# A change to a kernel

A Trainium2 kernel in raw Bass. Each change is traced through the code before it is run; then its result is given, and at the end why.

## The inputs

From the reference program:

~~~python
D_MODEL = 1024
BATCH = 1
SEQ = 512
DEPTH = 1
CHUNK = 64
Q_BLOCK = 128
ROPE_THETA = 10000.0
NORM_EPS = 1e-6
DA_HEADS = 4
DA_QK_DIM = 64
DA_V_DIM = 2 * DA_QK_DIM
DA_WIDTH = DA_HEADS * DA_V_DIM
HG_HEADS = 4
HG_DIM = 128
HG_WIDTH = HG_HEADS * HG_DIM
RW_HEADS = 8
RW_DIM = 64
RW_WIDTH = RW_HEADS * RW_DIM
RW_DECAY_LORA = 64
RW_A_LORA = 64
RW_V_LORA = 32
RW_GATE_LORA = 128
RW_GN_EPS = 64e-5
RW_COLS = (RW_WIDTH, RW_WIDTH, RW_WIDTH, RW_DECAY_LORA, RW_A_LORA, RW_GATE_LORA)
RW_SHIFT_WIDTH = sum(RW_COLS)
RW_SPLIT_IDX = tuple(np.cumsum(RW_COLS)[:-1].tolist())
N_BRANCHES = 3
FFN_HIDDEN = -(-8 * D_MODEL // (3 * 256)) * 256
ADA_WIDTH = 6 * D_MODEL
COL_SIZES = (
    2 * DA_HEADS * DA_QK_DIM, 2 * DA_HEADS * DA_QK_DIM, DA_WIDTH,
    HG_WIDTH, HG_WIDTH, HG_WIDTH, HG_WIDTH,
    RW_SHIFT_WIDTH,
    N_BRANCHES * D_MODEL,
)
IN_COLS = sum(COL_SIZES)
SPLIT_IDX = tuple(np.cumsum(COL_SIZES)[:-1].tolist())
~~~

The reference program's inputs, by name, type and shape:

~~~text
x: float32 [1, 512, 1024]
c: float32 [1, 1024]
positions: int32 [1, 512]
ada_w: float32 [1, 1024, 6144]
ada_b: float32 [1, 6144]
norm_mix_w: float32 [1, 1024]
norm_ffn_w: float32 [1, 1024]
w_in: float32 [1, 1024, 8448]
da_lambda: float32 [1, 4, 64]
da_subln_w: float32 [1, 128]
hg_lb: float32 [1, 512]
hg_norm_w: float32 [1, 128]
rw_mu: float32 [1, 1792]
rw_w0: float32 [1, 512]
rw_w2: float32 [1, 64, 512]
rw_a0: float32 [1, 512]
rw_a2: float32 [1, 64, 512]
rw_g2: float32 [1, 128, 512]
rw_k_k: float32 [1, 512]
rw_k_a: float32 [1, 512]
rw_r_k: float32 [1, 8, 64]
rw_gn_w: float32 [1, 512]
rw_gn_b: float32 [1, 512]
rw_v0: float32 [0, 512]
rw_v1: float32 [0, 512, 32]
rw_v2: float32 [0, 32, 512]
w_branch_a: float32 [1, 512, 1024]
w_branch_b: float32 [1, 512, 1024]
w_branch_c: float32 [1, 512, 1024]
w_out: float32 [1, 1024, 1024]
ffn_w_in: float32 [1, 1024, 5632]
ffn_w_out: float32 [1, 2816, 1024]
final_norm_w: float32 [1024]
~~~

## The kernel

This version passes the check below. Parts that the changes do not touch are left out, as marked.

~~~python
from contextlib import ExitStack
import concourse.bass as bass
from concourse import mybir
F32 = mybir.dt.float32
F32R = mybir.dt.float32r
U8 = mybir.dt.uint8
I32 = mybir.dt.int32
ALU = mybir.AluOpType
ACT = mybir.ActivationFunctionType
AX_X = mybir.AxisListType.X
P = 128
D = 1024
T = 512
KC = D // P
TB = T // P
# ... lines 16 to 47 left out
def early_parts():
    parts = []
    for u in range(N_EARLY):
        if E_RW <= u < E_RW + 8:
            parts.append((u // 2, u, 0, "rw", True, True))
        else:
            parts += [(u // 2, u, 4 * half, "h", half == 0, half == 1) for half in range(2)]
    return parts
# ... lines 56 to 58 left out
        end = total + sum(n for _, n in places)
# ... lines 60 to 64 left out
def panels_before(part):
    parts = early_parts()
    return parts[part][0] if part < len(parts) else N_EARLY // 2
ADA = (0, 4, 1, 5, 2, 6, 3, 7) + tuple(range(12, 20)) + tuple(range(8, 12)) + tuple(range(20, 24))
# ... lines 69 to 74 left out
def panel_stream(w_in, ada_w, wbr, w_out, f_in, f_out):
    def stationary(w, col, kc=KC):
        return w.rearrange("(k p) n -> p k n", p=P)[:, 0:kc, col:col + 256]
    def moving(w, half, col):
        return w.rearrange("(k p) n -> p k n", p=P)[:, 4 * half:4 * half + 4, col:col + 512]
    first = [("first", stationary(ada_w, 256 * n)) for n in ADA[:8]]
    late = [("ada", stationary(ada_w, 256 * n)) for n in ADA[8:]]
    rw = [("w", stationary(w_in, RW_U + 256 * n)) for n in range(7)]
    out = first[:2] + rw[:1] + first[2:4] + rw[1:2] + first[4:]
# ... lines 84 to 120 left out
        self.used, self.next = n, 0
    def add(self, *name, bank=None):
        if bank is None:
            bank = self.next
            self.next = (bank + 1) % self.used
        self.of[name] = (bank, self.count[bank])
        self.count[bank] += 1
def bank_plan():
    b = Banks()
    b.add("vectors")
# ... lines 131 to 137 stand in the diff
        b.add("h", 0, 2 * q)
        b.add("h", 0, 2 * q + 1)
        if q:
            b.add("ada", q)
            b.add("ada", 4 + q)
    for n in range(4):
        b.add("rw", n, bank=4 + n)
    b.rotate(8)
    late = list(ADA[8:])
    parts = early_parts()
    stretch_end = [0] + [stretch(place)[1] for place in ("rw end", "hg end", "da end")]
    def early(number):
        for part in parts[stretch_end[number]:stretch_end[number + 1]]:
            if part[4]:
                b.add("early", part[1], bank=7 if number == 2 else 6 + part[1] % 2)
    def late_ada(bank=None):
        if late:
            b.add("ada", late.pop(0), bank=bank)
# ... lines 156 to 189 left out
        last = c == PAIRS - 1
# ... lines 191 to 223 left out
    for tb in range(TB):
# ... lines 225 to 240 left out
    for tb in range(TB):
# ... lines 242 to 262 left out
        for tb in range(TB):
            b.add("out", n, tb)
    for kc in range(KC):
# ... lines 266 to 268 left out
    for kc in range(KC):
# ... lines 270 to 277 left out
    for tb in range(TB):
# ... lines 279 to 295 left out
def build(nc, x, ada_w, w_in, wba, wbb, wbc, w_out, f_in, f_out, w2, a2, g2,
# ... lines 297 to 299 left out
    with ExitStack() as ctx:
# ... lines 301 to 306 left out
        hhi = sb("hhi", [P, KC, T], F32R)
        h_place.append(nc.sbuf_base)
        hlo = sb("hlo", [P, KC, T], F32R)
# ... lines 310 to 313 left out
        ca = sb("ca", [P, KC])
        small = sb("small", [P, 160])
        ada_cols = sb("ada_cols", [P, 48])
        gmul = sb("gmul", [P, 2, KC])
        gate_row = sb("gate_row", [P, 2, D])
        ada_acc = sb("ada_acc", [P, 2, 2, 256])
# ... lines 320 to 330 left out
        x_in = at("x_in", 0, [P, TB, D])
        x_norm = at("x_norm", 16, [P, TB, D])
        h_tmp = at("h_tmp", 32, [P, 2, T])
        ca_wide = at("ca_wide", 44, [P, KC, 32])
        cond = [at(f"cond{n}", 48 + 8 * n, [P, KC, 256]) for n in range(COND)]
# ... lines 336 to 400 left out
        mg_hi = at("mg_hi", 60, [P, KC, T], F32R)
        mg_lo = at("mg_lo", 76, [P, KC, T], F32R)
# ... lines 403 to 410 left out
        d_lo = at("d_lo", 68, [P, 4, T], F32R)
        f_tmp = at("f_tmp", 76, [P, 2, T])
        final_row = at("final_row", 92, [P, D])
        y = at("y", 16, [P, TB, D])
        psum = [ctx.enter_context(nc.psum_tensor(f"bank{b}", [P, T], F32)) for b in range(BANKS)]
        bank_full = [ctx.enter_context(nc.semaphore(f"bank{b}_full")) for b in range(BANKS)]
        bank_free = [ctx.enter_context(nc.semaphore(f"bank{b}_free")) for b in range(BANKS)]
        raw_loaded = [ctx.enter_context(nc.semaphore(f"raw{s}_loaded")) for s in range(RAW)]
        def sem(name):
            return ctx.enter_context(nc.semaphore(name))
# ... lines 421 to 427 stand in the diff
        s_c_act = sem("c_act")
        s_constants_in = sem("constants_in")
        s_cos_sin = sem("cos_sin")
        s_d_hi = sem("d_hi")
        s_d_lo = sem("d_lo")
        s_da_hi = sem("da_hi")
        s_da_lo = sem("da_lo")
        s_da_out = sem("da_out")
        s_da_p = sem("da_p")
        s_da_rstd = sem("da_rstd")
# ... lines 438 to 464 left out
        s_hg_split = sem("hg_split")
        s_hg_sq = sem("hg_sq")
        s_lam_dot = sem("lam_dot")
        s_lam_exp = sem("lam_exp")
        s_lambda_in = sem("lambda_in")
        s_lora_in = sem("lora_in")
        s_masks = sem("masks")
        s_masks_in = sem("masks_in")
        s_max = sem("max")
        s_merged = sem("merged")
        s_mg_hi = sem("mg_hi")
        s_mg_sum = sem("mg_sum")
        s_normed = sem("normed")
        s_panel_hi = sem("panel_hi")
        s_panel_taken = sem("panel_taken")
        s_panel_used = sem("panel_used")
        s_positions_in = sem("positions_in")
        s_roped = sem("roped")
        s_rw_e_bk = sem("rw_e_bk")
        s_rw_e_r = sem("rw_e_r")
        s_rw_factor = sem("rw_factor")
        s_rw_recip = sem("rw_recip")
        s_rw_hi = sem("rw_hi")
        s_rw_k_k = sem("rw_k_k")
        s_rw_kk2 = sem("rw_kk2")
        s_rw_lora = sem("rw_lora")
# ... lines 491 to 511 left out
        s_x_in = [sem(f"x_in{tb}") for tb in range(TB)]
# ... lines 513 to 516 left out
        def up(semaphore):
            counts[semaphore.name] = counts.get(semaphore.name, 0) + 1
            return counts[semaphore.name]
        def bank_of(*use):
            return psum[plan.of[use][0]]
        def full(*use):
            bank, k = plan.of[use]
            return bank_full[bank], k + 1
        def free_sem(*use):
            return bank_free[plan.of[use][0]]
        def freed(*use):
            bank, k = plan.of[use]
            return bank_free[bank], k + 1
        weights = [n for n, (kind, _) in enumerate(panels) if kind == "w"]
        ends = panel_ends()
        assert len(ends) == len(weights)
        slots, freed_by = panel_slots()
        last_hi, last_lo = (tile[:, 0:4, :].rearrange("p k t -> p (k t)") for tile in (hhi, hlo))
        hi_slots = [whi[:, 0, :], whi[:, 1, :], spare_hi[:, :], last_hi]
        lo_slots = [wlo[:, 0, :], wlo[:, 1, :], spare_lo[:, :], last_lo]
        first_at = [i for i, (kind, _) in enumerate(panels) if kind == "first"]
        streamed = [i for i, (kind, _) in enumerate(panels) if kind != "first"]
        def taken_by(i):
            return streamed.index(i) + 1
# ... lines 541 to 550 stand in the diff
                eng.wait_ge(*full(*what))
            else:
                eng.wait_ge({"panel used": s_panel_used, "down k": s_down_k}[kind], what)
        def ada_slot(n):
            return ADA.index(n) % 2
        def loaded(eng, n):
            if n in first_at:
                f = first_at.index(n)
                eng.wait_ge(s_cond_in[f], 16)
                return cond[f % COND][:, :, :].rearrange("p k n -> p (k n)")
            place, uses = raw_place(n)
            eng.wait_ge(raw_loaded[place], 16 * uses)
            a, cols = panels[n][1].shape[1:]
            return raw[:, place, 0:a * cols]
# ... lines 565 to 571 left out
        def second_ring(n):
            return h_tmp2[:, n % 2, 256 * (n // KC):256 * (n // KC) + 256]
        def second_half(tile, n):
            return tile[:, n % KC, 256 * (n // KC):256 * (n // KC) + 256]
# ... lines 576 to 582 left out
        SS, RSTD, OM_MU, OM_KA, BLAST, HLAST, MX, RS, LR, NLAM, SUBW, NB, SUM, FAC = (
            0, 4, 8, 22, 42, 74, 90, 96, 98, 100, 101, 104, 110, 116)
        def col(k, n=1):
            return small[:, k:k + n]
# ... lines 587 to 597 left out
            return ap.rearrange("p (c t) -> p c t", t=64)
        block = ctx.enter_context(nc.Block())
        @block.sync
        def _(sp):
            sp.dma_start(vrow[:, :], vecs).then_inc(s_vectors_in, 16)
            sp.dma_start(cst[:, 0:N_FIRST], consts[:, 0:N_FIRST]).then_inc(s_constants_in, 16)
            for tb in range(TB):
                sp.dma_start(x_in[:, tb, :], x[tb * P:tb * P + P, :]).then_inc(s_x_in[tb], 16)
            for n, (kind, src) in enumerate(panels):
                if kind == "first":
# ... lines 608 to 613 stand in the diff
                if taken_by(n) > RAW:
                    sp.wait_ge(s_panel_taken, taken_by(n) - RAW)
                a, cols = src.shape[1:]
                dst = raw[:, place, 0:a * cols].rearrange("p (a n) -> p a n", a=a)
# ... lines 618 to 625 stand in the diff
                pool.dma_start(gate_row[:, g, :], gate_b[3 * D * g + 2 * D:3 * D * g + 3 * D].rearrange(
                    "(a n) -> a n", a=1).to_broadcast([P, D])).then_inc(s_gate_bias_in, 16)
            gate_bias(0)
            pool.dma_start(lora_w[0:64, 0, :], w2).then_inc(s_lora_in, 16)
            pool.dma_start(lora_w[64:128, 0, :], a2).then_inc(s_lora_in, 16)
            pool.dma_start(lora_w[:, 1, :], g2).then_inc(s_lora_in, 16)
            pool.wait_ge(s_masks_in, 16)
            nc.gpsimd.tensor_copy(lev64[:, :, :], lev_f32[:, :, :]).then_inc(s_masks, 1)
            pool.wait_ge(s_masks, up(s_masks))
            pool.wait_ge(s_rw_state, 1)
# ... lines 636 to 673 left out
        def _(act):
            do = nc.scalar.activation
            split_next = [0]
            def split_hi():
# ... lines 678 to 681 left out
                src = loaded(act, weights[m])
                if freed_by[m] is not None:
                    slot_released(act, freed_by[m])
                elif m == len(weights) - 1:
                    act.wait_ge(*full("ffn", FFN // 256 - 1, 1, 1))
                do(hi_slots[slots[m]][:, 0:src.shape[1]], src, ACT.Copy).then_inc(s_panel_hi, 1)
                act.wait_ge(s_panel_hi, up(s_panel_hi))
            evicted = [0]
            def early(place):
                for part in early_parts()[:stretch(place)[1]]:
# ... lines 692 to 698 left out
                    do(stage[:, u % 2, :], bank_of("early", u)[:, :], ACT.Copy).then_inc(free_sem("early", u), 1)
# ... lines 700 to 703 left out
            def norm_root(k, tb, src, dst):
# ... lines 705 to 707 left out
                    act.wait_ge(s_x_in[tb], 16)
                do(dst[:, tb, :], src[:, tb, :], ACT.Square, accum_out=col(SS + tb)).then_inc(s_act_step, 1)
                act.wait_ge(s_act_step, up(s_act_step))
                do(col(RSTD + tb), col(SS + tb), ACT.Sqrt, scale=1.0 / D, bias=cst[:, C_EPS:C_EPS + 1])\
                    .then_inc(s_rms, 1)
                act.wait_ge(s_rms, up(s_rms))
            def norm_scaled(k, tb, src, dst):
                act.wait_ge(s_rstd, TB * k + tb + 1)
                do(dst[:, tb, :], src[:, tb, :], ACT.Copy, scale=col(RSTD + tb)).then_inc(s_normed, 1)
                act.wait_ge(s_normed, up(s_normed))
# ... lines 718 to 729 stand in the diff
                if kc >= 2:
                    act.wait_ge(s_h_lo, kc - 1)
                do(h_tmp[:, kc % 2, :], bank_of("h", 0, kc)[:, :], ACT.Identity, scale=gmul[:, 0, kc:kc + 1],
                   bias=ada_cols[:, kc:kc + 1]).then_inc(free_sem("h", 0, kc), 1)
                act.wait_ge(*freed("h", 0, kc))
                do(hhi[:, kc, :], h_tmp[:, kc % 2, :], ACT.Copy).then_inc(s_h_hi, 1)
                act.wait_ge(s_h_hi, up(s_h_hi))
            def second_h(n):
                q, kc = divmod(n, KC)
                if second_by_act(n):
                    act.wait_ge(s_gmul, 5)
                    act.wait_ge(*full("h", 1, q, kc))
                    if n >= 2:
                        act.wait_ge(s_h_lo, 8 + n - 1)
                    do(second_ring(n), bank_of("h", 1, q, kc)[:, 0:256], ACT.Identity, scale=gmul[:, 1, kc:kc + 1],
                       bias=ada_cols[:, 24 + kc:24 + kc + 1]).then_inc(free_sem("h", 1, q, kc), 1)
                act.wait_ge(*freed("h", 1, q, kc))
                do(second_half(hhi, n), second_ring(n), ACT.Copy).then_inc(s_h_hi, 1)
                act.wait_ge(s_h_hi, up(s_h_hi))
            act.wait_ge(*freed("vectors"))
            do(ca[:, :], vc[:, V_C:V_C + KC], ACT.Silu).then_inc(s_c_act, 1)
            act.wait_ge(s_c_act, up(s_c_act))
# ... lines 752 to 769 stand in the diff
                if n:
                    split_hi()
                for b in (2 * n, 2 * n + 1):
                    act.wait_ge(*full("rw", b))
                    ps = bank_of("rw", b)
                    if b >= 2:
                        act.wait_ge(*freed("rw", b - 2))
                    elif b == 0:
                        act.wait_ge(s_u_prev_zero, 1)
                    do(u_prev[:, b % 2, 1:T + 1], ps[:, :], ACT.Copy, scale=vc[:, V_MU + b:V_MU + b + 1])\
# ... lines 780 to 806 left out
            do(shifted[:, :, 1:65], chunks(cum), ACT.Exp, scale=-DECAY).then_inc(s_rw_e_r, 1)
            act.wait_ge(s_rw_e_r, up(s_rw_e_r))
            do(col(FAC, 32), chunks(cum)[:, :, 63], ACT.Exp, scale=-DECAY).then_inc(s_rw_factor, 1)
            act.wait_ge(s_rw_factor, up(s_rw_factor))
            do(cum[:, :, :], cum[:, :, :], ACT.Exp, scale=DECAY).then_inc(s_rw_e_bk, 1)
# ... lines 812 to 814 left out
            def take_values(n):
                act.wait_ge(*full("rw v", n))
                ps = bank_of("rw v", n)
                do(UV[n % 2][0][HALF[0], :], ps[HALF[0], :], ACT.Copy).then_inc(s_rw_values, 1)
                act.wait_ge(s_rw_values, up(s_rw_values))
                do(UV[n % 2][1][HALF[1], :], ps[HALF[1], :], ACT.Copy).then_inc(free_sem("rw v", n), 1)
                act.wait_ge(*freed("rw v", n))
            def take_first(n):
                for g in range(2):
                    act.wait_ge(*full("rw n", n, g))
                    ps = bank_of("rw n", n, g)
                    do(LX[:, 4 * g:4 * g + 4, :], by_chunk(ps[:, 0:256]), ACT.Copy, scale=-1.0)\
                        .then_inc(free_sem("rw n", n, g), 1)
                    act.wait_ge(*freed("rw n", n, g))
            def take_t(n, i):
                act.wait_ge(*full("rw t", n, i))
                do(LX[:, :, :], by_chunk(bank_of("rw t", n, i)[:, :]), ACT.Copy).then_inc(free_sem("rw t", n, i), 1)
                act.wait_ge(*freed("rw t", n, i))
            def take_keys(c, ab):
                act.wait_ge(*full("rw kb", c, ab))
                do(KBtok[ab][:, :], bank_of("rw kb", c, ab)[:, :], ACT.Copy).then_inc(free_sem("rw kb", c, ab), 1)
                act.wait_ge(*freed("rw kb", c, ab))
            def take_r(c, ab):
                new = HALF[1 - ab]
                for g in range(2):
                    act.wait_ge(*full("rw r", c, ab, g))
                    ps = bank_of("rw r", c, ab, g)
                    do(rhs_u[new, g, :], ps[new, 0:256], ACT.Copy, scale=-1.0).then_inc(free_sem("rw r", c, ab, g), 1)
                    act.wait_ge(*freed("rw r", c, ab, g))
            def take_u(c, ab):
                new = HALF[1 - ab]
                act.wait_ge(*full("rw u", c, ab))
                do(UV[c % 2][ab][new, :], bank_of("rw u", c, ab)[new, :], ACT.Copy).then_inc(free_sem("rw u", c, ab), 1)
                act.wait_ge(*freed("rw u", c, ab))
            def take_o(c):
                act.wait_ge(*full("rw o", c))
                do(AR[:, :, 2 * c:2 * c + 2, 0, :], bank_of("rw o", c)[:, :].rearrange("p (h s t) -> p h s t", h=4, s=2),
                   ACT.Copy).then_inc(free_sem("rw o", c), 1)
# ... lines 853 to 860 left out
            for c in range(PAIRS - 1):
                if c == 2:
                    act.wait_ge(s_lam_dot, 2)
                    do(col(LR, 2), col(LR, 2), ACT.Exp).then_inc(s_lam_exp, 1)
# ... lines 865 to 902 left out
            for c in range(4):
                act.wait_ge(*full("rw var", c))
                ps = bank_of("rw var", c)
                do(epi[:, c, :], ps[:, :], ACT.Ln, scale=1.0 / 64, bias=cst[:, C_GEPS:C_GEPS + 1])\
                    .then_inc(free_sem("rw var", c), 1)
                act.wait_ge(*freed("rw var", c))
            do(epi[:, :, :], epi[:, :, :], ACT.Exp, scale=-0.5).then_inc(s_rw_rstd, 1)
# ... lines 910 to 913 left out
            do(oc_hi[:, :, :], epi2[:, :, :], ACT.Copy).then_inc(s_rw_hi, 1)
# ... lines 915 to 921 left out
            do(q_lev[:, :, :], q_lev[:, :, :], ACT.Exp, scale=-1.0).then_inc(s_act_step, 1)
# ... lines 923 to 929 left out
            for tb in range(TB):
                act.wait_ge(*full("hg v", tb))
                ps = bank_of("hg v", tb)
                do(Hv[:, tb, :], ps[:, :], ACT.Copy).then_inc(free_sem("hg v", tb), 1)
# ... lines 934 to 942 left out
            for i in range(LEVELS):
# ... lines 944 to 951 left out
                for h, c in [divmod(n, TB - 1) for n in range(2 * i - 2, 2 * i)] if i else ():
                    toks = slice(c * P, c * P + P)
                    do(Hk[:, h, toks], U[:, h, toks], ACT.Exp, bias=col(BLAST + TB * h + c)).then_inc(s_hg_e_left, 1)
# ... lines 955 to 960 left out
            for ab, rows in enumerate(HALF):
                do(ST[rows, :, :, 64 * ab:64 * ab + 64], near[rows, :, :, :], ACT.Copy).then_inc(s_hg_near, 1)
                act.wait_ge(s_hg_near, up(s_hg_near))
            do(ST[HALF[1], :, :, 0:64].rearrange("p c h t -> p (c h) t"),
               bcast(cst[HALF[1], C_ONES:C_ONES + 64].unsqueeze(1), 64, 16, 64), ACT.Copy, scale=0.0).then_inc(s_hg_near, 1)
            act.wait_ge(s_hg_near, up(s_hg_near))
            for half in range(2):
                act.wait_ge(*full("hg x", half))
                ps = bank_of("hg x", half)
                do(ST[HALF[0], 2 * half:2 * half + 2, :, 64:128], ps[HALF[0], :].rearrange("p (c h t) -> p c h t", c=2, h=4),
                   ACT.Copy).then_inc(free_sem("hg x", half), 1)
# ... lines 972 to 974 left out
            for c in range(TB - 1):
                act.wait_ge(*full("hg tok", c))
                do(k_tok[:, c, :], bank_of("hg tok", c)[:, :], ACT.Copy).then_inc(free_sem("hg tok", c), 1)
# ... lines 978 to 980 left out
            for c in range(TB):
# ... lines 982 to 985 left out
                do(q_lev[:, :, c * P:c * P + P], ps[:, :].rearrange("p (h t) -> p h t", h=4), ACT.Copy)\
# ... lines 987 to 992 left out
            for h in range(4):
                act.wait_ge(*full("hg ss", h))
                ps = bank_of("hg ss", h)
                do(Z[:, h, :], ps[:, :], ACT.Ln, scale=1.0 / P, bias=cst[:, C_EPS:C_EPS + 1])\
# ... lines 997 to 999 left out
            do(Z[:, :, :], Z[:, :, :], ACT.Exp, scale=-0.5).then_inc(s_hg_rstd, 1)
# ... lines 1001 to 1003 left out
            for h in range(4):
                do(ob_hi[:, h, :], q_lev[:, h, :], ACT.Copy).then_inc(s_hg_hi, 1)
# ... lines 1006 to 1008 left out
            for tb in range(TB):
                act.wait_ge(*full("da v", tb))
                ps = bank_of("da v", tb)
                do(v_tok[:, tb, :], ps[:, :], ACT.Copy).then_inc(free_sem("da v", tb), 1)
                act.wait_ge(*freed("da v", tb))
            early(("da", 0))
            for t_ in range(4 * TB + 5):
                n = (t_ % TB + 1) * P
                h = t_ // 4 - 1
                if t_ < 4 * TB:
                    for m in range(2):
# ... lines 1020 to 1023 left out
                        do(prob[:, t_ % 3, m, 0:n], ps[:, 0:n], ACT.Exp, scale=0.125, bias=col(NB + 2 * (t_ % 3) + m),
                           accum_out=col(SUM + 2 * (t_ % 3) + m)).then_inc(free_sem("da s", t_, m), 1)
                        act.wait_ge(*freed("da s", t_, m))
                if 1 <= t_ <= 4 * TB:
# ... lines 1028 to 1030 left out
                    do(probT[(t_ - 1) % 2][:, 0:n], ps[:, 0:n], ACT.Copy).then_inc(free_sem("da pt", t_ - 1), 1)
# ... lines 1032 to 1034 left out
                if h >= 0 and t_ % 4 == 1:
# ... lines 1036 to 1039 left out
                    do(att[:, :], ps[:, :], ACT.Copy).then_inc(free_sem("da o", h), 1)
# ... lines 1041 to 1043 left out
                elif h >= 0 and t_ % 4 == 2:
                    act.wait_ge(*full("da ss", h))
                    ps = bank_of("da ss", h)
                    do(att2[:, :], ps[:, :], ACT.Ln, scale=1.0 / P, bias=cst[:, C_EPS:C_EPS + 1])\
                        .then_inc(free_sem("da ss", h), 1)
                    act.wait_ge(*freed("da ss", h))
                    do(att2[:, :], att2[:, :], ACT.Exp, scale=-0.5).then_inc(s_da_rstd, 1)
                    act.wait_ge(s_da_rstd, up(s_da_rstd))
                h = t_ // 4 - 2
                if h >= 0 and t_ % 4 == 0:
                    act.wait_ge(s_da_out, h + 1)
                    do(oa_hi[:, h, :], att[:, :], ACT.Copy).then_inc(s_da_hi, 1)
# ... lines 1056 to 1063 left out
            for j in range(4):
# ... lines 1065 to 1068 left out
                for m in range(2):
                    act.wait_ge(s_mg_sum, 2 * j + m + 1)
                    do(mg_hi[:, 2 * j + m, :], mg[:, m, :], ACT.Copy).then_inc(s_mg_hi, 1)
# ... lines 1072 to 1077 left out
            for n in range(2 * KC):
                if n == 4:
                    norm(1, 2, x1, x1_norm)
                elif n == 8:
# ... lines 1082 to 1097 left out
            for j in range(FFN // 256):
                for k in range(2):
# ... lines 1100 to 1102 left out
                    do(d_hi[:, kk % 4, :], hid[:, kk, :], ACT.Copy).then_inc(s_d_hi, 1)
                    act.wait_ge(s_d_hi, up(s_d_hi))
                split_hi()
            for tb in range(TB):
                act.wait_ge(s_x2_ready, 2 * tb + 2)
                do(y[:, tb, :], x1[:, tb, :], ACT.Square, accum_out=col(SS + tb)).then_inc(s_act_step, 1)
                act.wait_ge(s_act_step, up(s_act_step))
                do(col(RSTD + tb), col(SS + tb), ACT.Sqrt, scale=1.0 / D, bias=cst[:, C_EPS:C_EPS + 1])\
# ... lines 1111 to 1114 left out
        def _(dve):
# ... lines 1116 to 1119 left out
            def stt(out_, a, s_, b, op0, op1):
                return v.scalar_tensor_tensor(out=out_, in0=a, scalar=s_, in1=b, op0=op0, op1=op1)
            def ts(out_, a, s1, op0, s2=None, op1=None):
                if op1 is None:
                    return v.tensor_scalar(out_, a, s1, None, op0)
                return v.tensor_scalar(out_, a, s1, s2, op0, op1)
            def ada_sum(n, i):
                src = loaded(dve, i).rearrange("p (k n) -> p k n", k=KC)
                if ADA.index(n) >= 2:
                    dve.wait_ge(*full("ada", ADA[ADA.index(n) - 2]))
                for k in range(KC):
                    acc = ada_acc[:, ada_slot(n), k % 2, :]
                    if k < 2:
                        ts(acc, src[:, k, :], ca[:, k:k + 1], ALU.mult).then_inc(s_ada_step, 1)
                        step = up(s_ada_step)
                    elif k < KC - 1:
                        dve.wait_ge(s_ada_step, step - 1)
                        stt(acc, src[:, k, :], ca[:, k:k + 1], acc, ALU.mult, ALU.add).then_inc(s_ada_step, 1)
# ... lines 1138 to 1146 stand in the diff
                section = n // 4
                if section in (2, 5):
                    dve.wait_ge(s_gate_bias_in, 16 * (1 + section // 3))
                    row = gate_row[:, section // 3, (n % 4) * 256:(n % 4) * 256 + 256]
                    tt(row, ps[:, 0:256], row, ALU.add).then_inc(free_sem("ada", n), 1)
                    dve.wait_ge(*freed("ada", n))
                else:
                    tt(ada_cols[:, 2 * n:2 * n + 2], ps[:, 0:2], vc[:, V_ADAB + 2 * n:V_ADAB + 2 * n + 2], ALU.add)\
                        .then_inc(free_sem("ada", n), 1)
                    dve.wait_ge(*freed("ada", n))
            def take_panel():
# ... lines 1158 to 1162 left out
                src = loaded(dve, i)
                dve.wait_ge(s_panel_hi, m + 1)
                n = src.shape[1]
                tt(lo_slots[slots[m]][:, 0:n], src, hi_slots[slots[m]][:, 0:n].bitcast(F32), ALU.subtract)\
                    .then_inc(s_panel_taken, 1)
                dve.wait_ge(s_panel_taken, up(s_panel_taken))
                while i + 1 < len(panels) and panels[i + 1][0] == "ada":
                    i += 1
                    late_sum(i)
            def late_sum(i):
                ada_sum(ADA[8 + taken[0]], i)
# ... lines 1174 to 1177 left out
            def row_rstd(k, tb):
                dve.wait_ge(s_rms, TB * k + tb + 1)
                v.reciprocal(col(RSTD + tb), col(RSTD + tb)).then_inc(s_rstd, 1)
                dve.wait_ge(s_rstd, up(s_rstd))
            def norm_scale(k, first, last):
                weight = V_NF if k else V_NM
                stt(gmul[:, k, first:last], ada_cols[:, 24 * k + 8 + first:24 * k + 8 + last], 1.0,
                    vc[:, weight + first:weight + last], ALU.add, ALU.mult).then_inc(s_gmul, 1)
# ... lines 1186 to 1190 left out
            def second_scaled(n):
                q, kc = divmod(n, KC)
                if n < 2 * KC and not second_by_act(n):
# ... lines 1194 to 1196 left out
                    ts(second_ring(n), bank_of("h", 1, q, kc)[:, 0:256], gmul[:, 1, kc:kc + 1], ALU.mult,
# ... lines 1198 to 1209 left out
            ts(col(OM_MU, 14), vc[:, V_MU:V_MU + 14], -1.0, ALU.mult, 1.0, ALU.add).then_inc(s_dve_step, 1)
            dve.wait_ge(s_dve_step, up(s_dve_step))
            ts(col(OM_KA, 4), vc[:, V_KA:V_KA + 4], -1.0, ALU.mult, 1.0, ALU.add).then_inc(s_dve_step, 1)
            dve.wait_ge(s_dve_step, up(s_dve_step))
            ts(col(SUBW), vc[:, V_SUB:V_SUB + 1], 1.0 - LAM_INIT, ALU.mult).then_inc(s_dve_step, 1)
            dve.wait_ge(s_dve_step, up(s_dve_step))
            dve.wait_ge(s_c_act, 1)
            v.tensor_copy(ca_wide[:, :, 0:1], ca[:, :].unsqueeze(2)).then_inc(s_ca_wide, 1)
            dve.wait_ge(s_ca_wide, up(s_ca_wide))
            def conditioned(q):
                ada_out(q)
                ada_out(4 + q)
# ... lines 1222 to 1240 stand in the diff
            v.memset(u_prev[:, :, 0:1], 0.0).then_inc(s_u_prev_zero, 1)
            dve.wait_ge(s_u_prev_zero, up(s_u_prev_zero))
            first_low(6)
            first_low(7)
            dve.wait_ge(s_constants_late, 16)
            dve.wait_ge(s_masks, 1)
            for n in range(7):
                if n:
                    take_panel()
                for b in (2 * n, 2 * n + 1):
# ... lines 1251 to 1254 left out
                    stt(dst, ps[:, :], col(OM_MU + b), u_prev[:, b % 2, 0:T], ALU.mult, ALU.add)\
                        .then_inc(free_sem("rw", b), 1)
                    dve.wait_ge(*freed("rw", b))
                for k in range(sum(LATE_WITH[:n]), sum(LATE_WITH[:n + 1])):
                    ada_out(ADA[8 + k])
            for c in range(4):
                ts(A[:, c, :], K[:, c, :], vc[:, V_KK + c:V_KK + c + 1], ALU.mult).then_inc(s_rw_k_k, 1)
# ... lines 1262 to 1276 left out
            ts(bonus[:, :], bank_of("rw kk")[0:8, :], 1e-24, ALU.max).then_inc(free_sem("rw kk"), 1)
            dve.wait_ge(*freed("rw kk"))
            early("rw kn")
            for c in range(4):
                dve.wait_ge(*freed("rw a", c))
                ts(kfac[:, c, :], B[:, c, :], vc[:, V_KA + c:V_KA + c + 1], ALU.mult, col(OM_KA + c), ALU.add)\
# ... lines 1283 to 1289 left out
            for c in range(4):
                stt(decay[:, c, :], R[:, c, :], vc[:, V_RK + c:V_RK + c + 1], K[:, c, :], ALU.mult, ALU.mult)\
# ... lines 1292 to 1314 left out
            for src, place in ((K, 0), (B, 1)):
                for ab in range(2):
                    tt(keys[:, :, ab, place ^ ab, :], pairs(src)[:, :, ab, :], pairs(cum)[:, :, ab, :], ALU.mult)\
# ... lines 1318 to 1328 left out
            def angles(x_):
                dst = ang[:, x_, :]
                if x_:
# ... lines 1332 to 1334 left out
                    ts(ang[:, 2, :], ang[:, 2, :], cst[:, C_FREQ:C_FREQ + 1], ALU.mult).then_inc(s_dve_step, 1)
                    dve.wait_ge(s_dve_step, up(s_dve_step))
                ts(turns[:, :], ang[:, 2, :], 1.0 / TWO_PI, ALU.mult, 0.0 if x_ else 0.25, ALU.add)\
                    .then_inc(s_dve_step, 1)
                dve.wait_ge(s_dve_step, up(s_dve_step))
                ts(turns[:, :], turns[:, :], ROUND, ALU.add).then_inc(s_dve_step, 1)
                dve.wait_ge(s_dve_step, up(s_dve_step))
                ts(turns[:, :], turns[:, :], ROUND, ALU.subtract).then_inc(s_dve_step, 1)
                dve.wait_ge(s_dve_step, up(s_dve_step))
                stt(dst, turns[:, :], -TURN[0], ang[:, 2, :], ALU.mult, ALU.add).then_inc(s_dve_step, 1)
                dve.wait_ge(s_dve_step, up(s_dve_step))
                stt(dst, turns[:, :], -TURN[1], dst, ALU.mult, ALU.add).then_inc(s_dve_step, 1)
                dve.wait_ge(s_dve_step, up(s_dve_step))
                stt(dst, turns[:, :], -TURN[2], dst, ALU.mult, ALU.add).then_inc(s_dve_step, 1)
                dve.wait_ge(s_dve_step, up(s_dve_step))
                ts(dst, dst, 0.0 if x_ else TWO_PI / 4, ALU.add).then_inc(s_dve_step, 1)
                dve.wait_ge(s_dve_step, up(s_dve_step))
                ts(dst, dst, 3.1415925, ALU.min, -3.1415925, ALU.max).then_inc(s_angles, 1)
                dve.wait_ge(s_angles, up(s_angles))
            id8 = bcast(cst[:, C_ID64:C_ID64 + 64].unsqueeze(1), P, 8, 64)
            fac = col(FAC, 32).rearrange("p (a c) -> p a c", c=8)
# ... lines 1356 to 1400 left out
            for c in range(PAIRS - 1):
# ... lines 1402 to 1404 left out
                elif c == 1:
                    angles(0)
                    dve.wait_ge(s_lambda_in, 16)
                    for x_ in range(2):
# ... lines 1409 to 1411 left out
                        v.reduce_sum(col(LR + x_), pair[:, 0, :], AX_X).then_inc(s_lam_dot, 1)
# ... lines 1413 to 1424 left out
            stt(col(NLAM), col(LR + 1), -LAM_INIT, col(LR), ALU.add, ALU.subtract).then_inc(s_dve_step, 1)
# ... lines 1426 to 1433 left out
            for k in range(2):
                ada_out(ADA[18 + k])
            early("rw mean")
            dve.wait_ge(*freed("rw o", PAIRS - 1))
            for c in range(4):
                dve.wait_ge(*full("rw mean", c))
                ps = bank_of("rw mean", c)
                stt(o_rows(c), by_chunk(ps[:, :]), -1.0 / 64, o_rows(c), ALU.mult, ALU.add).then_inc(free_sem("rw mean", c), 1)
# ... lines 1442 to 1451 left out
            for c in range(4):
                ts(o_rows(c), o_rows(c), vc[:, V_GNW + c:V_GNW + c + 1], ALU.mult, vc[:, V_GNB + c:V_GNB + c + 1], ALU.add)\
# ... lines 1454 to 1470 left out
            stt(k_lev[:, :, :], Z[:, :, :], 0.0, q_lev[:, :, :], ALU.min, ALU.subtract).then_inc(s_dve_step, 1)
# ... lines 1472 to 1503 left out
            def gather(lev, row):
                mask = bcast(lev64[:, row, :].unsqueeze(1), P, 8, 64)
# ... lines 1506 to 1529 left out
            for c in range(TB - 1):
# ... lines 1531 to 1535 left out
                else:
                    for h in range(4):
                        stt(Hs[:, c + 1, h, :], Hs[:, c, h, :], col(HLAST + TB * h + c), ps[:, h * P:h * P + P], ALU.mult, ALU.add)\
# ... lines 1539 to 1550 left out
            for h in range(4):
                tt(q_lev[:, h, :], q_lev[:, h, :], Z[:, h, :], ALU.mult).then_inc(s_dve_step, 1)
                dve.wait_ge(s_dve_step, up(s_dve_step))
                stt(q_lev[:, h, :], q_lev[:, h, :], vc[:, V_HGN:V_HGN + 1], Hg[:, h, :], ALU.mult, ALU.mult)\
# ... lines 1555 to 1574 left out
            for t_ in range(4 * TB + 5):
                if t_ < 4 * TB:
                    n, nb = (t_ % TB + 1) * P, NB + 2 * (t_ % 3)
                    for m in range(2):
                        dve.wait_ge(*full("da s", t_, m))
                        v.reduce_max(col(MX + m), bank_of("da s", t_, m)[:, 0:n], AX_X).then_inc(s_dve_step, 1)
                        dve.wait_ge(s_dve_step, up(s_dve_step))
                        ts(col(nb + m), col(MX + m), -0.125, ALU.mult).then_inc(s_max, 1)
                        dve.wait_ge(s_max, up(s_max))
                if 1 <= t_ <= 4 * TB:
# ... lines 1585 to 1587 left out
                    v.reciprocal(col(RS, 2), col(SUM + 2 * r, 2)).then_inc(s_dve_step, 1)
                    dve.wait_ge(s_dve_step, up(s_dve_step))
                    tt(col(LR), col(RS + 1), col(NLAM), ALU.mult).then_inc(s_dve_step, 1)
                    dve.wait_ge(s_dve_step, up(s_dve_step))
                    p0, p1 = prob[:, r, 0, 0:n], prob[:, r, 1, 0:n]
                    ts(p0, p0, col(RS), ALU.mult).then_inc(s_dve_step, 1)
                    dve.wait_ge(s_dve_step, up(s_dve_step))
                    stt(p0, p1, col(LR), p0, ALU.mult, ALU.add).then_inc(s_da_p, 1)
# ... lines 1596 to 1599 left out
                if h >= 0 and t_ % 4 == 3:
                    dve.wait_ge(s_da_rstd, h + 1)
                    stt(att[:, :], att[:, :], col(SUBW), att2[:, :], ALU.mult, ALU.mult).then_inc(s_da_out, 1)
# ... lines 1603 to 1641 left out
            norm_scale(1, 0, KC)
# ... lines 1643 to 1661 left out
            for n in range(2 * KC):
                if n == 3:
                    row_rstd(1, 2)
                elif n == 5:
                    add_mix(1, 3)
                if n == KC - 1:
# ... lines 1668 to 1699 left out
            for tb in range(TB):
# ... lines 1701 to 1709 left out
                stt(y[:, tb, :], x1[:, tb, :], col(RSTD + tb), final_row[:, :], ALU.mult, ALU.mult)\
# ... lines 1711 to 1713 left out
        def _(pe):
# ... lines 1715 to 1718 left out
            ada_at = [i for i, (kind, _) in enumerate(panels) if kind == "ada"]
            def begin(*use):
                bank, k = plan.of[use]
                assert k == started[bank], use
                started[bank] += 1
                if k:
                    pe.wait_ge(bank_free[bank], k)
                return psum[bank]
            def end(instruction, *use):
                instruction.then_inc(bank_full[plan.of[use][0]], 1)
            def mm(out_, lhsT, rhs, start=True, stop=True):
                return t.matmul(out_, lhsT, rhs, start=start, stop=stop, skip_group_check=True)
            def next_panel():
                m = m_next[0]
                m_next[0] += 1
                pe.wait_ge(s_panel_taken, taken_by(weights[m]))
                return slots[m]
            def split3(ps, w, x_, first, last):
                mm(ps, w[0], x_[0], first, False)
# ... lines 1738 to 1748 left out
            def moving_units(xs, uses, between=None, past_block=None):
                tiles = [begin(*u) for u in uses]
                for half in range(2):
                    slot = next_panel()
                    for tb, ps in enumerate(tiles):
                        for k in range(4):
                            kk, cols_ = 4 * half + k, slice(T * k, T * k + T)
                            toks = slice(tb * P, tb * P + P)
                            last = split3(ps[:, :], (xs[0][:, kk, toks], xs[1][:, kk, toks]),
                                          (hi_slots[slot][:, cols_], lo_slots[slot][:, cols_]), kk == 0, kk == KC - 1)
                        if half:
                            end(last, *uses[tb])
                            if past_block:
                                past_block(tb)
                    if not half:
                        last.then_inc(s_panel_used, 1)
# ... lines 1765 to 1779 stand in the diff
                else:
                    for m in range(2):
                        for x_ in range(parts):
                            last = mm(ps[:, m:m + 1], acc[:, x_, P * m:P * m + P], ones[:, 0:1], x_ == 0, x_ == parts - 1)
                end(last, "ada", n)
            def late_ada():
                ada(ADA[late_next[0]])
                late_next[0] += 1
            def transposes(kcs):
                pe.wait_ge(s_normed, TB)
                for kc in kcs:
                    ps = begin("h", 0, kc)
                    for tb in range(TB):
                        last = t.transpose(ps[:, tb * P:tb * P + P], x_norm[:, tb, kc * P:kc * P + P], ident)
                    end(last, "h", 0, kc)
            def second_transposes(q, kcs):
                pe.wait_ge(s_normed, TB + 2 * q + 2)
                for kc in kcs:
                    ps = begin("h", 1, q, kc)
                    for x_ in range(2):
                        last = t.transpose(ps[:, x_ * P:x_ * P + P], x1_norm[:, 2 * q + x_, kc * P:kc * P + P], ident)
                    end(last, "h", 1, q, kc)
            early_slot = [0]
            def early(place):
                inputs = {"h": (hhi, hlo), "rw": (oc_hi, oc_lo)}
                number, at, _ = stretch(place)
                for part in range(at, at + dict(EARLY[number])[place]):
                    panel, u, k0, source, begins, ends_ = early_parts()[part]
                    if part == 0 or panels_before(part - 1) != panel:
                        early_slot[0] = next_panel()
# ... lines 1810 to 1812 left out
                    for k in range(k0, k0 + 4):
                        at_ = slice(256 * k + P * (u % 2), 256 * k + P * (u % 2) + P)
                        last = split3(ps[:, :], (hi_slots[slot][:, at_], lo_slots[slot][:, at_]),
                                      (inputs[source][0][:, k, :], inputs[source][1][:, k, :]),
                                      begins and k == k0, ends_ and k == k0 + 3)
                    if ends_:
                        end(last, "early", u)
            h_in = (hhi, hlo)
            pe.wait_ge(s_vectors_in, 16)
            pe.wait_ge(s_constants_in, 16)
# ... lines 1823 to 1835 stand in the diff
                    for m, ps in enumerate(tiles):
                        at_ = slice(256 * kc + P * m, 256 * kc + P * m + P)
                        last = split3(ps[:, :], (hi_slots[slot][:, at_], lo_slots[slot][:, at_]),
# ... lines 1839 to 1870 stand in the diff
                for m in range(2):
                    stationary_unit(slot, m, h_in, KC, "rw", 2 * n + m)
                for _ in range(LATE_WITH[n]):
                    late_ada()
            pe.wait_ge(s_constants_late, 16)
            early("rw lora")
            pe.wait_ge(s_lora_in, 48)
            pe.wait_ge(s_rw_lora, 1)
            for c in range(4):
                ps = begin("rw w", c)
# ... lines 1881 to 2203 left out
            for half in range(2):
                slot = next_panel()
                for tb, ps in enumerate(tiles):
                    for k in range(4):
# ... lines 2208 to 2210 left out
                        last = split3(ps[:, :], (mg_hi[:, kk, toks], mg_lo[:, kk, toks]),
                                      (hi_slots[slot][:, cols_], lo_slots[slot][:, cols_]), kk == 0, kk == KC - 1)
# ... lines 2213 to 2217 left out
            for tb in range(TB):
# ... lines 2219 to 2221 left out
                for kk in range(KC):
                    slot, cols_, toks = out_slots[kk // 4], slice(T * (kk % 4), T * (kk % 4) + T), slice(tb * P, tb * P + P)
                    last = split3(ps[:, :], (mg_hi[:, kk, toks], mg_lo[:, kk, toks]),
                                  (hi_slots[slot][:, cols_], lo_slots[slot][:, cols_]), kk == 0, kk == KC - 1)
# ... lines 2226 to 2228 left out
            first = [begin("ffn", 0, 0, m) for m in range(2)]
            def first_units(q, kcs):
                toks = slice(256 * q, 256 * q + 256)
                for kc in kcs:
                    pe.wait_ge(s_h_lo, 8 + 8 * q + kc + 1)
                    for m, ps in enumerate(first):
                        at_ = slice(256 * kc + P * m, 256 * kc + P * m + P)
                        last = split3(ps[:, toks], (hi_slots[slot][:, at_], lo_slots[slot][:, at_]),
                                      (hhi[:, kc, toks], hlo[:, kc, toks]), kc == 0, kc == KC - 1)
                        if q and kc == KC - 1:
                            end(last, "ffn", 0, 0, m)
            first_units(0, range(KC))
# ... lines 2241 to 2243 left out
            first_units(1, range(2, KC))
            for j in range(FFN // 256):
                for which in range(2):
                    if j or which:
                        slot = next_panel()
                        for m in range(2):
                            stationary_unit(slot, m, h_in, KC, "ffn", j, which, m)
# ... lines 2251 to 2272 left out
def constants():
# ... lines 2274 to 2290 left out
    for row in (0, 64):
        c[row, C_MA:C_MA + 64] = 1.0
        c[row, C_MB + 64:C_MB + P] = -2.0 ** 100
# ... lines 2294 to 2334 left out
~~~

## The check

Each version is built for the chip and then run in the instruction-level simulator with its race detector on. The run must end, and the outputs must be finite and agree with the reference within bounds. A version can fail by a data race, a semaphore race, a deadlock, NaN or inf, wrong values, a read of memory that it has not written, or a refusal by the build. The simulator fills memory that was never written with NaN and refuses most reads of bytes that still belong to an earlier tile.

## Change 1, to the kernel above

~~~diff
--- before.py
+++ after.py
@@ -131,7 +131,8 @@
     b.rotate(4)
     b.next = 1
     for q in range(4):
-        b.add("scale", q)
+        b.add("row", 2 * q)
+        b.add("row", 2 * q + 1)
         if q == 0:
             b.add("ada", q)
             b.add("ada", 4 + q)
@@ -421,7 +422,6 @@
         s_act_step = sem("act_step")
         s_ada_step = sem("ada_step")
         s_cond_in = [sem(f"cond_in{f}") for f in range(8)]
-        s_shift_sum = sem("shift_sum")
         s_ca_wide = sem("ca_wide")
         s_constants_late = sem("constants_late")
         s_angles = sem("angles")
@@ -541,10 +541,7 @@
         def raw_place(i):
             return streamed.index(i) % RAW, streamed.index(i) // RAW + 1
         def cond_released(eng, f):
-            if f % 2:
-                eng.wait_ge(*full("scale", f // 2))
-            else:
-                eng.wait_ge(s_shift_sum, f // 2 + 1)
+            eng.wait_ge(*full("row", f))
         def slot_released(eng, m):
             kind, what = ends[m]
             if kind == "bank":
@@ -608,6 +605,8 @@
                     f = first_at.index(n)
                     if f >= COND:
                         cond_released(sp, f - COND)
+                    elif f >= 2:
+                        sp.wait_ge(s_cond_in[f - 2], 16)
                     sp.dma_start(cond[f % COND][:, :, :], src).then_inc(s_cond_in[f], 16)
                     continue
                 place = raw_place(n)[0]
@@ -618,8 +617,7 @@
                 sp.dma_start(dst, src).then_inc(raw_loaded[place], 16)
         @block.gpsimd
         def _(pool):
-            pool.wait_ge(s_shift_sum, 4)
-            pool.wait_ge(*full("scale", 3))
+            pool.wait_ge(*full("row", 7))
             pool.dma_start(cst[:, N_FIRST:NCONST], consts[:, N_FIRST:NCONST]).then_inc(s_constants_late, 16)
             pool.dma_start(lev_f32[:, :, :], levels.rearrange("p (l c) -> p l c", c=64)).then_inc(s_masks_in, 16)
             def gate_bias(g):
@@ -718,12 +716,12 @@
             def norm(k, tb, src, dst):
                 norm_root(k, tb, src, dst)
                 norm_scaled(k, tb, src, dst)
-            def scale_row(q):
-                act.wait_ge(*full("scale", q))
-                if q:
-                    act.wait_ge(*full("ada", 4 + q - 1))
-                do(ada_acc[:, 1, 0, :], bank_of("scale", q)[:, 0:256], ACT.Copy).then_inc(free_sem("scale", q), 1)
-                act.wait_ge(*freed("scale", q))
+            def row(f):
+                act.wait_ge(*full("row", f))
+                if f >= 2:
+                    act.wait_ge(*full("ada", ADA[f - 2]))
+                do(ada_acc[:, f % 2, 0, :], bank_of("row", f)[:, 0:256], ACT.Copy).then_inc(free_sem("row", f), 1)
+                act.wait_ge(*freed("row", f))
             def first_h(kc):
                 act.wait_ge(s_gmul, kc // 2 + 1)
                 act.wait_ge(*full("h", 0, kc))
@@ -752,18 +750,19 @@
             act.wait_ge(s_constants_in, 16)
             for tb in range(TB):
                 norm_root(0, tb, x_in, x_norm)
-            for tb in range(TB):
-                norm_scaled(0, tb, x_in, x_norm)
-            scale_row(0)
+            row(0)
+            row(1)
             split_hi()
             first_h(0)
             first_h(1)
-            scale_row(1)
+            row(2)
+            row(3)
             split_hi()
             first_h(2)
             first_h(3)
             for q in range(2, 4):
-                scale_row(q)
+                row(2 * q)
+                row(2 * q + 1)
                 first_h(2 * q)
                 first_h(2 * q + 1)
             for n in range(7):
@@ -1138,9 +1137,8 @@
                         step = up(s_ada_step)
                     else:
                         dve.wait_ge(s_ada_step, step)
-                        done = s_shift_sum if n < 4 else s_panel_taken
-                        stt(acc, src[:, k, :], ca[:, k:k + 1], acc, ALU.mult, ALU.add).then_inc(done, 1)
-                        dve.wait_ge(done, up(done))
+                        stt(acc, src[:, k, :], ca[:, k:k + 1], acc, ALU.mult, ALU.add).then_inc(s_panel_taken, 1)
+                        dve.wait_ge(s_panel_taken, up(s_panel_taken))
             def ada_out(n):
                 dve.wait_ge(*full("ada", n))
                 ps = bank_of("ada", n)
@@ -1222,19 +1220,17 @@
                 norm_scale(0, 2 * q, 2 * q + 2)
             for tb in range(TB):
                 row_rstd(0, tb)
-            ada_sum(0, first_at[0])
+                ts(x_norm[:, tb, :], x_in[:, tb, :], col(RSTD + tb), ALU.mult).then_inc(s_normed, 1)
+                dve.wait_ge(s_normed, up(s_normed))
             conditioned(0)
             take_panel()
             first_low(0)
             first_low(1)
-            ada_sum(1, first_at[2])
             conditioned(1)
             take_panel()
             first_low(2)
             first_low(3)
-            ada_sum(2, first_at[4])
             conditioned(2)
-            ada_sum(3, first_at[6])
             first_low(4)
             first_low(5)
             conditioned(3)
@@ -1765,15 +1761,13 @@
                         if between:
                             between()
             def ada(n):
-                if n < 4:
-                    pe.wait_ge(s_shift_sum, n + 1)
-                elif n < 8:
-                    pe.wait_ge(*freed("scale", n - 4))
+                if n < 8:
+                    pe.wait_ge(*freed("row", ADA.index(n)))
                 else:
                     pe.wait_ge(s_panel_taken, taken_by(ada_at[ADA.index(n) - 8]))
                 ps = begin("ada", n)
                 acc = ada_acc[:, ada_slot(n), :, :]
-                parts = 1 if 4 <= n < 8 else 2
+                parts = 1 if n < 8 else 2
                 if n // 4 in (2, 5):
                     for x_ in range(2):
                         last = mm(ps[:, 0:256], ones, acc[:, x_, :], x_ == 0, x_ == 1)
@@ -1823,13 +1817,13 @@
             ps = begin("vectors")
             end(t.transpose(ps[:, 0:NVEC], vrow[:, :], cst[0:NVEC, C_ID:C_ID + NVEC]), "vectors")
             pe.wait_ge(s_ca_wide, 1)
-            def scale(q):
-                src = loaded(pe, first_at[2 * q + 1]).rearrange("p (k n) -> p k n", k=KC)
-                ps = begin("scale", q)
+            def row(f):
+                src = loaded(pe, first_at[f]).rearrange("p (k n) -> p k n", k=KC)
+                ps = begin("row", f)
                 for k in range(KC):
                     rows = slice(32 * (k % 4), 32 * (k % 4) + 32)
                     last = mm(ps[rows, 0:256], ca_wide[:, k, :], src[:, k, :], k < 4, k >= KC - 4)
-                end(last, "scale", q)
+                end(last, "row", f)
             def unit_part(slot, n, tiles, kcs):
                 for kc in kcs:
                     pe.wait_ge(s_h_lo, kc + 1)
@@ -1839,32 +1833,36 @@
                                       (hhi[:, kc, :], hlo[:, kc, :]), kc == 0, kc == KC - 1)
                         if kc == KC - 1:
                             end(last, "rw", 2 * n + m)
-            scale(0)
+            row(0)
+            row(1)
             ada(0)
             ada(4)
             transposes((0, 1))
-            scale(1)
+            units = [[begin("rw", 2 * n + m) for m in range(2)] for n in range(2)]
+            row(2)
+            row(3)
             transposes((2, 3))
             ada(1)
             ada(5)
-            units = [[begin("rw", 2 * n + m) for m in range(2)] for n in range(2)]
             first = [next_panel()]
             unit_part(first[0], 0, units[0], (0, 1))
+            row(4)
             first.append(next_panel())
             unit_part(first[1], 1, units[1], (0, 1))
-            unit_part(first[0], 0, units[0], (2, 3))
-            scale(2)
+            row(5)
             transposes((4, 5))
             ada(2)
             ada(6)
+            unit_part(first[0], 0, units[0], (2, 3))
             unit_part(first[1], 1, units[1], (2, 3))
-            scale(3)
+            row(6)
+            row(7)
             transposes((6, 7))
             ada(3)
+            ada(7)
             unit_part(first[0], 0, units[0], (4, 5))
-            ada(7)
+            unit_part(first[1], 1, units[1], (4, 5))
             unit_part(first[0], 0, units[0], (6, 7))
-            unit_part(first[1], 1, units[1], (4, 5))
             unit_part(first[1], 1, units[1], (6, 7))
             for n in range(2, 7):
                 slot = next_panel()
~~~

### Trace

1. The hunks, in order.
- `bank_plan`: four `scale` uses become eight `row` uses, in a rotation over banks 0 to 3.
- The semaphore `s_shift_sum` goes.
- `cond_released`: every release of a `cond` slot is now `full("row", f)`.
- SP queue: for f from 2 to COND-1 a wait on `s_cond_in[f - 2]` is added.
- Pool: the opening waits become `full("row", 7)`.
- ACT: `scale_row(q)` becomes `row(f)`, writing `ada_acc[:, f % 2, 0, :]`.
- ACT sequence: the four `norm_scaled(0, ...)` calls go, and eight `row` calls appear.
- DVE `ada_sum`: the last step always increments `s_panel_taken`.
- DVE sequence: the `ada_sum(0..3)` calls go. A `ts` into `x_norm` is added per tb, incrementing `s_normed` and waiting on `up(s_normed)`.
- PE `ada`: for n < 8 it waits on `freed("row", ADA.index(n))`, with one part.
- PE: `scale` becomes `row`, and the opening order changes.

2. Banks. With `rotate(4)` and `next = 1`, taking the rotation from `add`: row0 b1, row1 b2, ada0 b3, ada4 b0, h0 b1, h1 b2; row2 b3, row3 b0, h2 b1, h3 b2, ada1 b3, ada5 b0; row4 b1, row5 b2, h4 b3, h5 b0, ada2 b1, ada6 b2; row6 b3, row7 b0, h6 b1, h7 b2, ada3 b3, ada7 b0. The PE issue order is row0, row1, ada0, ada4, h0, h1, row2, row3, h2, h3, ada1, ada5, row4, row5, h4, h5, ada2, ada6, row6, row7, h6, h7, ada3, ada7. Bank by bank this is the plan's order, so `assert k == started[bank]` holds. The `rw` units take banks 4 to 7 by `bank=4 + n`, clear of the rest.

3. The row matmuls. Each writes `ps[rows, 0:256]` with rows 32·(k % 4) onward. Starts come at k = 0..3 and stops at k = 4..7. Do the four starts erase each other? The Trainium skill, page PSUM, gives the zero region as the bank times the quadrants written, so four starts in four quadrants do not interfere. All 128 partitions are written before ACT copies `[:, 0:256]`.

4. `ada_acc` slots. The order `0, 4, 1, 5, 2, 6, 3, 7` gives row f slot f % 2, and `ada_slot(n)` is `ADA.index(n) % 2`, the same slot. Row 2 overwrites slot 0 after `full("ada", ADA[0])`, that is ada0. Row 7 overwrites slot 1 after `full("ada", ADA[5])`, ada6, the former user of slot 1. PE reads after `freed("row", index)`. Only part 0 is written and `parts` is 1, so the unwritten part 1 is not read. The first late sum, index 8, waits on `full("ada", ADA[6])` and so follows the slot's reader. This closes.

5. `cond` and SP. For f >= COND the slot is refilled after PE's row f-COND has completed. For smaller f the added wait is on a DMA two earlier on the same stream, already issued, reaching 16. Neither can form a cycle by itself. The removed `s_shift_sum` waits have replacements in Pool, `cond_released` and `ada`; no printed use remains.

6. `s_panel_taken`. Previously `ada_sum` with n < 4 counted on `s_shift_sum`. Now no n < 8 reaches `ada_sum` in the printed code, so the counts met by `taken_by(i)` still hold: streamed panels only.

7. The moved normalisation. ACT runs `norm_root(0, tb, ...)`: Square writes `x_norm[:, tb, :]`, a wait on `s_act_step` follows, then Sqrt increments `s_rms`. DVE's `row_rstd(0, tb)` waits on `s_rms` at tb + 1, takes the reciprocal and waits on `s_rstd`. The new `ts` then overwrites `x_norm` and reads `x_in` and `col(RSTD + tb)`. The data order is sound, and the operands are ordinary fp32 SBUF tensors plus a `[P, 1]` scalar.

8. The number in the new wait. `dve.wait_ge(s_normed, up(s_normed))` takes its value from `counts[semaphore.name]`, a count kept by semaphore name while the kernel is being written out. Who else calls `up(s_normed)`? `norm_scaled` on ACT does: `.then_inc(s_normed, 1)` then `act.wait_ge(s_normed, up(s_normed))`. It still serves the second norm, as in `norm(1, 2, x1, x1_norm)`. PE's `pe.wait_ge(s_normed, TB + 2 * q + 2)` needs 6 and 8, so four second-norm increments are expected after the first four.

9. The order of counting. The ACT body stands before the DVE body in the file. Before the change all eight calls were ACT's, in program order: 1 to 4 for the first norm, 5 to 8 for the second. With the bodies run in file order, ACT's second norm now takes 1 to 4. DVE's first `up(s_normed)` then returns 5, followed by 6, 7 and 8. Could `counts` restart per engine? `up` has no engine key; the line creating `counts` is left out, as are any resets, and so is the code that runs the bodies.

10. DVE by hand on that order. At tb = 0, `ts` raises `s_normed` from 0 to 1, and DVE waits for 5. The other increments are DVE's own for tb = 1..3, behind this wait, and ACT's second norm. ACT reaches the second norm only after `first_h(0)`, which waits on `s_gmul >= 1`. That comes from `norm_scale` in `conditioned(0)` on DVE, behind the same wait. PE stands in `transposes((0, 1))` at `pe.wait_ge(s_normed, TB)`, needing 4 with 1 present. So `s_normed` stays at 1 for ever.

11. Does any other order escape? If the DVE body were run before ACT's, DVE would get 1 to 4 and ACT 5 to 8, and all would be right. The printed file order is sync, gpsimd, ACT, DVE, PE, so that would need bodies reordered. A per-engine restart of the counts would also give DVE 1 to 4, but ACT's second-norm waits would then be 1 to 4, already satisfied by the first norm. That would leave those waits too weak to guard the new increments.

12. Remaining places. Without step 10, the PE order would close: `next_panel` for units 0 and 1 follows `take_panel`, which follows `conditioned(0)` and `conditioned(1)`. Those need only ada0, ada4, ada1 and ada5, all issued earlier. `unit_part` (0, 1) of unit 1 needs the second panel, whose ACT split follows row 3, also issued earlier. Rows 4 and 5 come before `transposes((4, 5))`, and ACT takes them after `first_h(3)`. First-h 2 and 3 need `transposes((2, 3))` and ada1 and ada5, issued ahead of row 4. No second cycle is found.

13. Weighing. The banks, slots, matmul quadrants and DMA releases close. The one fault is that the shared trace-time count gives the early DVE wait a value that includes ACT's later increments: 5 is asked when 1 is present, on every schedule, once the bodies are written out in file order. The forecast is a hang in the first normalisation, with some room left because the running of the bodies and the creation of `counts` are not printed.

Verdict before the run: it deadlocks (chance of passing: 9 in 100).

### Result

The version deadlocked.

~~~text
DeadlockException: Deadlock detected!
simulate(): machine quiescent with 5 timeline(s) still parked — deadlock:
  Core 0: ACT waits for DVE, DVE waits for ACT.
  Core 0: ACT is stuck at I-492 (EventSemaphore, just before kernel.py:730): gmul (Sem150) is 0 and must be >= 1. DVE I-2232 (TensorScalarPtr, kernel.py:1120) would add 1, but comes 13 instructions after I-2211, where DVE is stuck; 4 more instructions would add to it.
  Core 0: DVE is stuck at I-2211 (EventSemaphore, just before kernel.py:1178): normed (Sem181) is 1 and must be >= 5. ACT I-1797 (Activation, kernel.py:714) would add 1, but comes 775 instructions after I-492, where ACT is stuck; 6 more instructions would add to it.
  Core 0: PL is stuck at I-369 (DMACopy, kernel.py:621): bank0_full (Sem100) is 2 and must be >= 6. PE I-4582 (Matmult, kernel.py:1726) would add 1, but comes 26 instructions after I-4553, where PE is stuck; 71 more instructions would add to it.
  Core 0: PE is stuck at I-4553 (EventSemaphore, just before kernel.py:1787): normed (Sem181) is 1 and must be >= 4. ACT I-1797 (Activation, kernel.py:714) would add 1, but comes 775 instructions after I-492, where ACT is stuck; 6 more instructions would add to it.
  Core 0: SP is stuck at I-177 (DMACopy, kernel.py:617): panel_taken (Sem183) is 0 and must be >= 1. DVE I-2236 (TensorTensor, kernel.py:1118) would add 1, but comes 15 instructions after I-2211, where DVE is stuck; 97 more instructions would add to it.
~~~

## Trying a fix

Steps 8 to 10 found it: DVE I-2211 asks `normed` for 5 with 1 present, because `up(s_normed)` had already counted ACT's four second-norm calls. Both `up(s_normed)` waits need totals in execution order: `tb + 1` on DVE and, so that ACT's wait is not too weak, `TB * k + tb + 1` in `norm_scaled`.

~~~diff
--- before.py
+++ after.py
@@ -713,5 +713,5 @@
                 act.wait_ge(s_rstd, TB * k + tb + 1)
                 do(dst[:, tb, :], src[:, tb, :], ACT.Copy, scale=col(RSTD + tb)).then_inc(s_normed, 1)
-                act.wait_ge(s_normed, up(s_normed))
+                act.wait_ge(s_normed, TB * k + tb + 1)
             def norm(k, tb, src, dst):
                 norm_root(k, tb, src, dst)
@@ -1222,5 +1222,5 @@
                 row_rstd(0, tb)
                 ts(x_norm[:, tb, :], x_in[:, tb, :], col(RSTD + tb), ALU.mult).then_inc(s_normed, 1)
-                dve.wait_ge(s_normed, up(s_normed))
+                dve.wait_ge(s_normed, tb + 1)
             conditioned(0)
             take_panel()
~~~

DVE now waits for 1 to 4, each reached by its own `ts`, and PE gets the 4 that `transposes` needs. ACT waits for 5 to 8 in the second norm, matching PE's 6 and 8, provided the left-out calls take `tb` in ascending order, as the `s_rstd` totals already require. The new bank and row order, which the hang kept from running to the end, could hide a second fault; its printed waits close, so a pass is likely. Chance of passing: 88 in 100.

The patched version passed the check.

The run confirms that `tb + 1` on DVE and `TB * k + tb + 1` on ACT let both norms finish and that the new row and bank order gives right values in the simulator; the patched version was not run on a chip. It cures the fault: the waits count in execution order, and no overlap or part of the change is given up. The ACT line was not tested alone. No other printed place needs mending.

## Why change 1 failed

The rule comes from the code: `up` keeps one build-time count per semaphore name, `counts[semaphore.name]`, whatever the engine. It therefore follows the order in which the bodies are written out, and a wait value taken from it is right only where it equals the total that the semaphore has reached at run time once the awaited increment has run.

Before the change ACT made all eight increments in its own order, so count and order agreed.

A chip would hang too: these are real semaphore waits that nothing can satisfy, a cause that the Trainium skill's page on debugging hangs lists.

The trace in hindsight. The verdict before the run was right. Steps 8 to 10 decided it. The bank plan of step 2 also fits the message: its list gives bank 0 five uses up to `row` 7, and with `vectors` before them `row` 7 is the sixth, the count that Pool asks of `bank0_full`.

Steps 9, 11 and 13 left open how the bodies are run and where `counts` is created, both on left-out lines; the wait for 5 settles that ACT's calls are counted before DVE's, without a restart. Step 11 saw that a value of 1 to 4 would leave ACT's second-norm waits too weak, and that is what the edit of the patch in `norm_scaled` prevents. Step 12 found no second cycle, and the patched version, which keeps the row, bank and slot changes of steps 2 to 6, ran to its end.

To carry over. When an increment moves from one engine to another while the old engine keeps other increments of the same semaphore, compare every wait value with the total reached at run time: a shared build-time counter follows the order in which the engine bodies are written out, which need not be the run-time order. Check the other engines' constants on that semaphore as well.
